# A change to a kernel

A Trainium2 kernel in raw Bass. Each change is traced through the code before it is run; then its result is given, and at the end why.

## The inputs

From the reference program:

~~~python
D_MODEL = 2048
BATCH = 1
SEQ = 256
DEPTH = 1
MIX_WIDTH = D_MODEL
HEAD_DIM = 128
ATTN_WIDTH = MIX_WIDTH // 2
ATTN_HEADS = ATTN_WIDTH // HEAD_DIM
POOL_WIDTH = MIX_WIDTH - ATTN_WIDTH
POOL_WINDOWS = (2, 4, 8, 16)
POOL_GROUPS = len(POOL_WINDOWS)
POOL_GROUP_WIDTH = POOL_WIDTH // POOL_GROUPS
IN_WIDTH = 3 * ATTN_WIDTH + POOL_WIDTH
MOBA_BLOCK = 256
MOBA_TOPK = 3
Q_CHUNK = 64
REL_BUCKETS = 32
REL_MAX_DIST = 1024
D_FF = 256 * ((8 * D_MODEL // 3 + 255) // 256)
CONV_WIDTH = 3
EPS = 1e-6
NEG = -1e30
DEPTH_2 = 2
N_META = 16
GRID_W = 64
EPS_2 = 1e-5
N_EVEN = (DEPTH_2 + 1) // 2
N_ODD = DEPTH_2 // 2
SSD_HEAD_DIM = 64
SSD_WIDTH = D_MODEL
SSD_HEADS = SSD_WIDTH // SSD_HEAD_DIM
SSD_GROUPS = 8
SSD_STATE = 128
SSD_GN = SSD_GROUPS * SSD_STATE
SSD_CONV = 5
SSD_CONV_CH = SSD_WIDTH + 2 * SSD_GN
CHUNK = 128
CONV_WIDTH_2 = D_MODEL
CONV_KERNEL = 31
IN_E = sum(IN_E_SIZES)
OUT_E = SSD_WIDTH + CONV_WIDTH_2
NA_HEAD_DIM = 64
NA_WIDTH = D_MODEL
NA_KH = 8
NA_KW = 16
def setup_inputs(seed=0):
    out = dict(first_inputs(seed))
    for name, value in second_inputs(seed + 1).items():
        if name != "x":
            out[name + "_2"] = value
    return out
def setup_inputs(seed=0):
    import zlib
    import numpy as np
    out = dict(_drawn_inputs(seed))
    spreads = {}
    factors = {'attn_norm_g': 3.832,
     'q_norm_g': 8.0,
     'k_norm_g': 8.0,
     'ffn_norm_g': 3.633,
     'conv_b': 7.642,
     'e_norm_g_2': 3.909,
     'e_conv_b_2': 3.938,
     'e_ssd_norm_g_2': 6.029,
     'e_dw_b_2': 8.0,
     'e_ln_g_2': 8.0,
     'e_ln_b_2': 8.0,
     'o_norm_g_2': 8.0,
     'o_rpb_2': 8.0,
     'final_norm_g_2': 22.183,
     'e_D_2': 64.0}
    for name, (base, spread) in spreads.items():
        noise = np.random.default_rng([zlib.crc32(name.encode()), seed]).standard_normal(out[name].shape)
        drawn = base * np.exp(spread * noise) if base else spread * noise
        out[name] = __import__('jax').numpy.asarray(drawn.astype(out[name].dtype))
    for name, factor in factors.items():
        out[name] = (out[name] * factor).astype(out[name].dtype)
    return out
~~~

## The kernel

This version passes the check below. Parts that the changes do not touch are left out, as marked.

~~~python
from contextlib import ExitStack
import concourse.bass as bass
import numpy as np
from concourse import mybir
P = 128
D = 2048
KT = D // P
META = 16
SEQ = 256
TOK = META + SEQ
HEADS = 8
FF = 5632
FT = FF // P
RING = 4
CW = 8 * P
# ... lines 16 to 21 left out
NK, NR, NC, NS = 176, 88, 40, 44
# ... lines 23 to 69 left out
def program(nc, io):
    ctx = ExitStack()
    with ctx:
# ... lines 73 to 82 left out
        whi = [at(f"whi{s}", CW, F32R) for s in range(RING)]
        wlo = [at(f"wlo{s}", CW, F32R) for s in range(RING)]
# ... lines 85 to 87 left out
        LINES = 3 * 16
        th, tl = xhl[:, LINES:LINES + KT * SEQ], xhl[:, LINES + KT * SEQ:LINES + 2 * KT * SEQ]
# ... lines 90 to 93 left out
        ident = at("ident", P)
# ... lines 95 to 106 left out
        fh, fl = fhl[:, LINES:LINES + FT * SEQ], fhl[:, LINES + FT * SEQ:LINES + 2 * FT * SEQ]
# ... lines 108 to 168 left out
        oh, ol = ohl[:, LINES:LINES + KT * SEQ], ohl[:, LINES + KT * SEQ:LINES + 2 * KT * SEQ]
# ... lines 170 to 173 left out
        kt_ = at("kt", 4 * 72, F32, n0 + 7168)
# ... lines 175 to 188 left out
        bank = [ctx.enter_context(nc.psum_tensor(f"bank{n}", [P, 512], F32)) for n in range(8)]
# ... lines 190 to 235 left out
        def tok(t, k, i, per, off, n, wide=TOK):
            if isinstance(i, int):
                o = (per * i + k) * wide + off
                return t[:, o:o + n]
            return t[:, bass.ds(i * (per * wide) + (k * wide + off), n)]
# ... lines 241 to 254 left out
        def _(sp):
# ... lines 256 to 262 left out
            def stream(phase, weights, tiles, per_tile, width=CW, first_tile=0):
                n, chunks, _ = PHASES[phase]
                def body(i):
                    for j in range(chunks):
                        c = j % per_tile
                        wide = min(width, weights.shape[2] - c * width)
                        load(phase, i, j, weights, tiles, first_tile + j // per_tile, c * width, wide)
# ... lines 270 to 291 left out
            sp.dma_start(ident[:, :], io["c_ident"]).then_inc(sem("consts_in"), 16)
# ... lines 293 to 359 left out
        def _(pool):
# ... lines 361 to 443 left out
            def split(phase, i, j, lead=LEAD):
                s = (j + lead) % RING
                pool.wait_ge(sem("hi_done"), chunk(phase, i, j) + (lead + 1))
                nc.gpsimd.tensor_tensor(wlo[s][:, :], raw[s][:, :], whi[s][:, :].bitcast(F32),
# ... lines 448 to 478 left out
        def _(act):
# ... lines 480 to 489 left out
            def split(phase, i, j, lead=LEAD):
# ... lines 491 to 493 left out
                A.copy(whi[s][:, :], raw[s][:, :]).then_inc(sem("hi_done"), 1)
# ... lines 495 to 538 left out
            def first_hi(j):
                act.wait_ge(sem(f"raw_in{j}"), 16)
                A.copy(whi[j][:, :], raw[j][:, :]).then_inc(sem("hi_done"), 1)
            def scaled_hi(q):
                act.wait_ge(sem(f"x_in{q}"), 16)
                for n in range(XPARTS[q], XPARTS[q + 1]):
                    A.activation(th[:, n * SEQ:n * SEQ + SEQ], x[:, n * TOK + META:n * TOK + TOK], ACT.Identity,
# ... lines 546 to 551 left out
            A.copy(whi[0][:, 0:2 * P], raw[0][:, 0:2 * P]).then_inc(sem("hi_first"), 1)
# ... lines 553 to 555 left out
            A.copy(whi[0][:, 2 * P:CW], raw[0][:, 2 * P:CW]).then_inc(sem("hi_done"), 1)
# ... lines 557 to 586 left out
            def pool_hi(g):
                act.wait_ge(sem("pool_mm"), g + 1)
                for half in range(2):
                    n = 2 * g + half
                    ins = A.activation(fh[:, (8 + n) * SEQ:(9 + n) * SEQ],
# ... lines 592 to 881 left out
        def _(pe):
            T = nc.tensor
# ... lines 884 to 888 left out
            def product(phase, i, j, k, mh, ml, kts, width, off, n, start, stop, to=None, done=True):
# ... lines 890 to 894 left out
                for n_, kt in enumerate(kts):
                    r, o = kt % (4 if phase == "dt" else 8), kt * width + off
                    wh, wl = whi[s][:, r * P:r * P + P], wlo[s][:, r * P:r * P + P]
                    head, last = start and n_ == 0, stop and n_ == len(kts) - 1
                    to_, xh_, xl_ = (by_lines(a) for a in (out, mh[:, o:o + n], ml[:, o:o + n]))
                    T.matmul(to_, wh, xh_, start=head, stop=False)
                    T.matmul(to_, wh, xl_, start=False, stop=False)
                    ins = T.matmul(to_, wl, xh_, start=False, stop=last)
# ... lines 903 to 908 left out
            def stream_t(phase, i, j):
                product(phase, i, j, j // 2, th, tl, ktiles(j), SEQ, 0, SEQ, j % 2 == 0, j % 2 == 1)
            def norm(n, cols=TOK):
                T.matmul(bank[2][:, 0:cols], ones[:, :], acc[:, 0:cols], start=True,
                         stop=True).then_inc(sem("ss_done"), 1)
            def restart():
                for n in range(2):
                    T.transpose(bank[5][:, n * P:n * P + P], ident[:, :], ident[:, :])
            def pin_product(j, n, kts, done=True):
                product("pin", j // 4, j % 4, n % 2, th, tl, kts, SEQ, 0, SEQ, kts[0] == 0, kts[-1] == 15,
                        pin_bank[n], done)
            pe.wait_ge(sem("lo_first"), 1)
            for kt in range(8):
                pe.wait_ge(sem("xs_ready"), kt + 1)
                if kt < 2:
                    wh, wl = whi[0][:, kt * P:kt * P + P], wlo[0][:, kt * P:kt * P + P]
                    o = kt * SEQ
                    T.matmul(bank[0][:, 0:SEQ], wh, th[:, o:o + SEQ], start=kt == 0, stop=False)
                    T.matmul(bank[0][:, 0:SEQ], wh, tl[:, o:o + SEQ], start=False, stop=False)
                    T.matmul(bank[0][:, 0:SEQ], wl, th[:, o:o + SEQ], start=False, stop=False)
                else:
                    pin_product(0, 0, (kt,), kt == 7)
            for n in range(1, 4):
                pin_product(n, n, range(8))
            for kt in range(8, 16):
                pe.wait_ge(sem("xs_ready"), kt + 1)
                pin_product(4, 0, (kt,), kt == 15)
            pe.wait_ge(sem("onehot_in"), 16)
            o_ = VECS["rel"][0]
            T.matmul(bank[6][0:HEADS, 0:384], vec[0:33, o_:o_ + HEADS], onehot[0:33, :], start=True,
# ... lines 939 to 950 left out
            def scores(h):
                pe.wait_ge(sem("qkn_ready"), h)
                T.matmul(bank[3][:, 0:P], qkn[:, 0:P], qkn[:, SEQ:SEQ + P], start=True, stop=False)
                T.matmul(bank[3][:, P:384], qkn[:, P:SEQ], qkn[:, SEQ:2 * SEQ], start=False,
                         stop=True).then_inc(sem("scores_done"), 1)
            def turn_probs(h):
                pe.wait_ge(sem("p_ready"), h)
                for n in range(3):
                    ins = T.transpose(bank[5][:, n * P:n * P + P],
                                      sc[:, (0, P, 2 * P)[n]:(0, P, 2 * P)[n] + P], ident[:, :])
                ins.then_inc(sem("pt_done"), 1)
            def values(h):
                pe.wait_ge(sem("pts_ready"), h)
                pe.wait_ge(sem("vr_ready"), h)
                T.matmul(bank[4][:, 0:SEQ], vr[:, 0:P], pts[:, 0:SEQ], start=True, stop=False)
                T.matmul(bank[4][:, P:SEQ], vr[:, P:2 * P], pts[:, SEQ:384], start=False,
                         stop=True).then_inc(sem("pv_done"), 1)
            def turn_values(h, i, k):
                pe.wait_ge(sem("bank_free"), tile("qkv", i, k) + 3)
                for n in range(2):
                    ins = T.transpose(bank[6][:, n * P:n * P + P], vt[:, n * P:n * P + P], ident[:, :])
                ins.then_inc(sem("vtr_done"), 1)
            def pooling(g):
# ... lines 974 to 976 left out
                for half in range(2):
                    for kc in range(2):
                        o = (g % 2 * 2 + kc) * SEQ + half * P
                        m = (2 * g + kc) * TOK + META
                        ins = T.matmul(bank[7][:, half * SEQ:half * SEQ + SEQ], poolw[g // 2][:, o:o + P],
                                       praw[:, m:m + SEQ], start=kc == 0, stop=kc == 1)
                ins.then_inc(sem("pool_mm"), 1)
            def qkv(i, before=True, pooled=False):
                for j in range(12):
# ... lines 986 to 992 left out
                    if jj == 4:
                        pe.wait_ge(sem("sqq_ready"), i * 2 + (m + 1))
                        T.matmul(bank[2][:, :], ones[:, :], sqq[:, :], start=True,
# ... lines 996 to 1007 left out
            def mixing(n, part, kts, out=None, start=False, stop=False, done=True):
                product("mix", part, n, n % 2, fh, fl, kts, SEQ, 0, SEQ, start, stop, out, done)
# ... lines 1010 to 1029 left out
            for j in range(4):
                if j % 2 == 0:
                    pe.wait_ge(sem("bank_free"), tile("mix", 2, j // 2) - 1)
                product("mix", 2, j, j // 2, fh, fl, ktiles(j), SEQ, 0, SEQ, j % 2 == 0, j % 2 == 1)
            with pe.Fori(3, 8) as i:
                for j in range(4):
                    if j % 2 == 0:
                        pe.wait_ge(sem("bank_free"), tile("mix", i, j // 2) + 1)
                    product("mix", i, j, j // 2, fh, fl, ktiles(j), SEQ, 0, SEQ, j % 2 == 0, j % 2 == 1)
# ... lines 1039 to 1055 left out
            def down(i, again=False):
                for j in range(12):
                    kts = ktiles(j, 6, FT)
                    pe.wait_ge(sem("f_ready"), kts[-1] + 1)
                    product("down", i, j, j // 6, fh, fl, kts, SEQ, 0, SEQ, j % 6 == 0, j % 6 == 5)
# ... lines 1061 to 1075 left out
            for d in range(2):
                for n, from_ in enumerate(BLOCKS[d]):
                    o = (3 * d + n) * 64
                    T.transpose(bank[3][0:BK[n], o:o + 64], dtx[0:64, from_:from_ + BK[n]], ident[0:64, 0:64])
                    ins = T.transpose(bank[4][0:BK[n], o:o + 64], acs[0:64, from_:from_ + BK[n]],
                                      ident[0:64, 0:64])
            ins.then_inc(sem("dt_turned"), 1)
            stream_x("xbc", 0, 7)
            def similarity(S):
                pe.wait_ge(sem("cx_ready"), S.at(4, 2))
                b_, c_ = cx[S.add % 2][0], cx[S.add % 2][1]
                for d in range(2):
                    for n, (rows, o, w_) in enumerate(SEGS):
                        s_, t0 = BLOCKS[d][n], FROM[d][n]
                        ins = T.matmul(bank[6 + d][0:rows, o:o + w_], b_[:, s_:s_ + rows], c_[:, t0:t0 + w_],
                                       start=True, stop=True)
                ins.then_inc(sem("cb_done"), 1)
            def turning(S):
                pe.wait_ge(sem("cx_ready"), S.at(4, 4))
                pe.wait_ge(sem("masked"), S.at(1, 1))
                for d in range(2):
                    for k in range(2):
                        x_ = cx[S.add % 2][2 + k]
                        for n in range(2):
                            T.transpose(bank[4 + d][:, n * SEQ + k * P:n * SEQ + k * P + P],
                                        x_[:, BLOCKS[d][n]:BLOCKS[d][n] + P], ident[:, :])
                        o = d * SEQ + k * P
                        ins = T.transpose(bank[6][0:16, o:o + P], x_[:, BLOCKS[d][2]:BLOCKS[d][2] + 16],
                                          ident[:, :])
                ins.then_inc(sem("xt_done"), 1)
            def outputs(S, v):
# ... lines 1107 to 1111 left out
                for n, (_, o, w_) in enumerate(SEGS):
                    for h in range(2):
                        c, t0 = n * SEQ + k * P + 64 * h, FROM[d][n]
                        ins = T.matmul(bank[2 + k][64 * h:64 * h + 64, t0:t0 + w_], xr[d][:, c:c + 64],
# ... lines 1116 to 1167 left out
            def outa(i, begin=False, spread=False):
                for j in range(8):
# ... lines 1170 to 1177 left out
                    if begin and j == 3:
                        pe.wait_ge(sem("lsum_ready"), 1)
                        T.matmul(mean, ones[:, :], lsum[:, :], start=True,
                                 stop=True).then_inc(sem("mean_done"), 1)
                    if spread and j == 3:
                        pe.wait_ge(sem("lacc_ready"), 1)
                        T.matmul(bank[2][:, 0:TOK], ones[:, :], lacc[:, :], start=True,
# ... lines 1185 to 1194 left out
            def nscores(i):
                pe.wait_ge(sem("bank_free"), tile("na", i, 0) + 2)
                for b_ in range(2):
                    for h in range(2):
                        keys = kt_[64 * h:64 * h + 64, :].rearrange("p (r n) -> p r n", r=4)[:, :, 28 * b_:28 * b_ + NS]
                        out = bank[3 + 2 * b_ + h][:, 0:NK].rearrange("p (r n) -> p r n", r=4)
                        T.matmul(out, qt[64 * h:64 * h + 64, b_ * P:b_ * P + P], keys, start=True,
                                 stop=True).then_inc(sem("nscores_done"), 1)
            def nturn(i):
                pe.wait_ge(sem("np_ready"), i * 4)
                for h in range(2):
                    for b_ in range(2):
                        p_ = nsc[2 * b_ + h]
                        for n in range(2):
                            o = n * SEQ + b_ * P
                            ins = T.transpose(bank[3 + 2 * h][0:NR, o:o + P], p_[:, n * NR:n * NR + NR], ident[:, :])
                    ins.then_inc(sem("npt_done"), 1)
            def nvalues(i, back=0):
                pe.wait_ge(sem("nps_ready"), i * 2 - back * 2)
                pe.wait_ge(sem("nvr_ready"), i - back)
                for b_ in range(2):
                    for n in range(2):
                        for h in range(2):
                            c = (2 * b_ + n) * P + 64 * h
                            ins = T.matmul(bank[7][64 * h:64 * h + 64, b_ * P:b_ * P + P], nvr[0:NR, c:c + 64],
# ... lines 1220 to 1222 left out
            def nvturn():
                for n in range(4):
                    ins = T.transpose(bank[2][0:NR, n * P:n * P + P], nvt[:, n * NR:n * NR + NR], ident[:, :])
# ... lines 1226 to 1242 left out
                        nturn(i)
            na(0, False)
            na(1, True, False)
            with pe.Fori(2, NPAIR) as i:
                na(i, True)
            def projecting(n, n_tile, kts, start=False, stop=False, done=True):
                product("naout", n // 4, n % 4, n_tile % 2, oh, ol, kts, SEQ, 0, SEQ, start, stop,
                        {2: bank[2], 3: bank[3]}.get(n_tile), done)
            pe.wait_ge(sem("o_ready"), 8)
            pe.wait_ge(sem("bank_free"), tile("naout", 0, 0) + 1)
            projecting(0, 0, range(8), start=True)
            nvalues(NPAIR, 1)
            nscores(NPAIR)
            nvturn()
            pe.wait_ge(sem("bank_free"), tile("naout", 0, 1) + 1)
            projecting(1, 1, range(8), start=True)
            pe.wait_ge(sem("nvr_ready"), NPAIR)
            projecting(2, 2, range(8), start=True)
            nturn(NPAIR)
            pe.wait_ge(sem("o_ready"), 15)
            projecting(3, 0, range(8, 15), done=False)
            nvalues(NPAIR)
            projecting(4, 1, range(8, 15), done=False)
            projecting(5, 2, range(8, 15), done=False)
            pe.wait_ge(sem("o_ready"), 16)
            for n in range(3):
                projecting(3 + n, n, (15,), stop=True)
            projecting(6, 3, range(8), start=True)
            projecting(7, 3, range(8, 16), stop=True)
            for j in range(4):
                if j % 2 == 0:
                    pe.wait_ge(sem("bank_free"), tile("naout", 2, j // 2) - 1)
                product("naout", 2, j, j // 2, oh, ol, ktiles(j), SEQ, 0, SEQ, j % 2 == 0, j % 2 == 1)
                if j == 0:
                    restart()
            def last_products(i, last=False):
                for j in range(4):
                    if j % 2 == 0:
                        pe.wait_ge(sem("bank_free"), tile("naout", i, j // 2) + 1)
                    if last and j == 3:
                        pe.wait_ge(sem("acc_done"), 2 + 95)
                        T.matmul(bank[2][:, META:TOK], ones[:, :], acc[:, META:TOK], start=True, stop=False)
                    product("naout", i, j, j // 2, oh, ol, ktiles(j), SEQ, 0, SEQ, j % 2 == 0,
                            j % 2 == 1)
            with pe.Fori(3, 5) as i:
                last_products(i)
            restart()
            with pe.Fori(5, 7) as i:
                last_products(i)
            last_products(7, last=True)
            pe.wait_ge(sem("sq_done"), 96)
            T.matmul(bank[2][:, META:TOK], ones[:, :], sq[:, TOK + META:2 * TOK], start=False,
                     stop=True).then_inc(sem("ss_done"), 1)
            def shaped(ap, dims):
                return bass.AP(tensor=ap.tensor, offset=ap.offset, ap=[ap.ap[0]] + dims)
            def unread(n, a_, b_, order=(0, 1, 2), dims=None, cols=P, stride=None, fresh=True):
                if fresh:
                    for m in range(2):
                        T.transpose(bank[5][:, m * P:m * P + P], ident[:, :], ident[:, :])
                step = stride or (512 if n > 320 else 320)
                for kt in range(16):
                    r, s = kt % 8, kt // 8
                    wh, wl = whi[s][:, r * P:r * P + cols], wlo[s][:, r * P:r * P + cols]
                    oh_, ol_ = r * step + 16 * a_, 8 * step + r % 4 * step + 16 * b_
                    mh_, ml_, to_ = xhl[:, oh_:oh_ + n], xhl[:, ol_:ol_ + n], bank[5][0:cols, 0:n]
                    if dims:
                        mh_, ml_, to_ = (shaped(t, dims) for t in (mh_, ml_, to_))
                    for k in order:
                        w_, m_ = ((wh, mh_), (wh, ml_), (wl, mh_))[k]
                        T.matmul(to_, w_, m_, start=kt == 0 and k == order[0], stop=kt == 15 and k == order[-1])
            by17 = [[4, 4], [16, 17], [1, 4]]
            for a_ in range(4):
                for b_ in range(4):
                    unread(TOK, a_, b_)
            for a_ in range(4):
                unread(TOK, a_, a_, dims=by17)
                unread(TOK, a_, (a_ + 1) % 4, dims=by17)
            for a_ in range(4):
                for d_ in range(3):
                    unread(SEQ, a_, (a_ + d_) % 4)
# ... lines 1323 to 1335 stand in the diff
        def _(dve):
            V = nc.vector
            ch = Chain(dve, "vector_steps")
            dve.sem_inc(sem("lo_done"), RING)
            dve.sem_inc(sem("bank_free"), 2)
            dve.sem_inc(sem("acc_done"), 2)
            dve.sem_inc(sem("ln_acc"), 2)
            dve.sem_inc(sem("btm_free"), 1)
            def split(phase, i, j, lead=LEAD):
                s = (j + lead) % RING
                dve.wait_ge(sem("hi_done"), chunk(phase, i, j) + (lead + 1))
                V.tensor_tensor(wlo[s][:, :], raw[s][:, :], whi[s][:, :].bitcast(F32),
                                SUB).then_inc(sem("lo_done"), 1)
            def freed(phase, i, k, ins):
                ins.then_inc(sem("bank_free"), 1)
                dve.wait_ge(sem("bank_free"), tile(phase, i, k) + 3)
            def scaled(phase, i, j, k, out, r, n=TOK, roff=0):
                wait_chunk_done(dve, phase, i, j)
                freed(phase, i, k, V.tensor_tensor(out, pbank(phase, k)[:, 0:n],
                                                   r[:, roff:roff + n], MUL))
            def both(src, hi_, lo_, gain):
                ch.link(V.tensor_scalar(hi_, src, gain, None, MUL))
                return V.scalar_tensor_tensor(out=lo_, in0=src, scalar=gain, in1=hi_.bitcast(F32),
                                              op0=MUL, op1=SUB)
            def both_of(src, hi_, lo_):
                ch.link(V.tensor_scalar(hi_, src, 1.0, None, MUL))
                return V.tensor_tensor(lo_, src, hi_.bitcast(F32), SUB)
            def add_square(k, n):
                dve.wait_ge(sem("sq_done"), n + 1)
                dve.wait_ge(sem("acc_done"), n + 2)
                V.tensor_tensor(acc[:, :], acc[:, :], sq[:, k * TOK:k * TOK + TOK],
                                ADD).then_inc(sem("acc_done"), 1)
            def newton(out, var, r0, t):
                ch.link(V.tensor_tensor(t, r0, r0, MUL))
                ch.link(V.scalar_tensor_tensor(out=t, in0=t, scalar=-0.5, in1=var, op0=MUL, op1=MUL))
                ch.link(V.scalar_tensor_tensor(out=out, in0=t, scalar=1.5, in1=r0, op0=ADD, op1=MUL))
            def norm_begin(n, e, from_=0):
                dve.wait_ge(sem("ln_done"), n + 1)
                V.tensor_scalar(nv[:, from_:TOK], bank[2][:, from_:TOK], 1.0 / D, e, MUL,
                                ADD).then_inc(sem("nv_ready"), 1)
            def norm_end(n, out, from_=0):
                dve.wait_ge(sem("nv_ready"), n + 1)
                dve.wait_ge(sem("r0_ready"), n + 1)
                newton(out[:, from_:TOK], nv[:, from_:TOK], nt[:, from_:TOK], acc[:, from_:TOK])
            def norm(n, out, e, from_=0):
                norm_begin(n, e, from_)
                norm_end(n, out, from_)
            V.memset(eps[:, 0:1], EPS1)
            V.memset(eps[:, 1:2], EPS2)
            V.memset(ones[:, :], 1.0).then_inc(sem("ones_ready"), 1)
            def first_lo(j):
                dve.wait_ge(sem("hi_done"), j + 1)
                V.tensor_tensor(wlo[j][:, :], raw[j][:, :], whi[j][:, :].bitcast(F32),
                                SUB).then_inc(sem("lo_done"), 1)
            def scaled_lo(q):
                dve.wait_ge(sem(f"x_in{q}"), 16)
                for n in range(XPARTS[q], XPARTS[q + 1]):
                    o = slice(n * SEQ, n * SEQ + SEQ)
                    dve.wait_ge(sem("xh_ready"), n + 1)
                    V.scalar_tensor_tensor(out=tl[:, o], in0=x[:, n * TOK + META:n * TOK + TOK],
                                           scalar=vcol("g_attn", n), in1=th[:, o].bitcast(F32), op0=MUL,
                                           op1=SUB).then_inc(sem("xs_ready"), 1)
            def pin(n):
                wait_chunk_done(dve, "pin", *((1, n) if n < 4 else (n // 2, n % 2 * 2 + 1)))
                freed("pin", n // 2, n % 2, V.tensor_tensor(
                    praw[:, n * TOK + META:n * TOK + TOK], pin_bank[n][:, 0:SEQ], rs[0][:, META:TOK], MUL))
            dve.wait_ge(sem("hi_first"), 1)
            V.tensor_tensor(wlo[0][:, 0:2 * P], raw[0][:, 0:2 * P], whi[0][:, 0:2 * P].bitcast(F32),
                            SUB).then_inc(sem("lo_first"), 1)
            dve.wait_ge(sem("vec_in"), 16)
            scaled_lo(0)
            dve.wait_ge(sem("hi_done"), 1)
            V.tensor_tensor(wlo[0][:, 2 * P:CW], raw[0][:, 2 * P:CW], whi[0][:, 2 * P:CW].bitcast(F32),
                            SUB).then_inc(sem("lo_done"), 1)
            scaled_lo(1)
            scaled_lo(2)
            for j in range(1, 4):
                first_lo(j)
            scaled_lo(3)
            scaled_lo(4)
# ... lines 1416 to 1469 left out
            def head_out(h):
                dve.wait_ge(sem("pv_done"), h)
                o = slice((h - 1) * SEQ, h * SEQ) if isinstance(h, int) else bass.ds(h * SEQ - SEQ, SEQ)
                both_of(bank[4][:, 0:SEQ], fh[:, o], fl[:, o]).then_inc(sem("y_ready"), 1)
# ... lines 1474 to 1489 left out
            def pool_low(g):
                dve.wait_ge(sem("pool_hi"), g + 1)
                for half in range(2):
                    n = 2 * g + half
                    o = slice((8 + n) * SEQ, (9 + n) * SEQ)
                    ins = V.scalar_tensor_tensor(out=fl[:, o], in0=bank[7][:, half * SEQ:half * SEQ + SEQ],
                                                 scalar=vcol("pool_scale", n), in1=fh[:, o].bitcast(F32),
# ... lines 1497 to 1548 left out
            def residual(phase, ph, off, n, gain=None):
# ... lines 1550 to 1554 left out
                def landed(i, j, k, from_, ready):
# ... lines 1556 to 1558 left out
                    if phase == "mix":
                        both(xt, tok(th, k, i, 2, 0, SEQ, SEQ), tok(tl, k, i, 2, 0, SEQ, SEQ),
# ... lines 1561 to 1627 left out
            def up(i, last=False):
# ... lines 1629 to 1641 left out
                both_of(cg[:, :], tok(fh, 0, i, 1, 0, SEQ, SEQ),
                        tok(fl, 0, i, 1, 0, SEQ, SEQ)).then_inc(sem("f_ready"), 1)
# ... lines 1644 to 1971 left out
            def pair_out(i, back=0):
# ... lines 1973 to 1976 left out
                both_of(no[:, :], oh[:, o], ol[:, o]).then_inc(sem("o_ready"), 1)
# ... lines 1978 to 1982 left out
            def view(ap, dims):
                return bass.AP(tensor=ap.tensor, offset=ap.offset, ap=[ap.ap[0]] + dims)
            def keyed(i, j, k, to, r_):
                wait_chunk_done(dve, "na", i, j)
                from_ = pbank("na", k)
                if to is nvt:
                    meta, rows, dims = [[216, 2], [NS, 4], [1, 4]], [[172, 2], [NS, 4], [1, NC]], [[24, 2], [64, 4], [1, NC]]
                else:
                    meta, rows, dims = [[68, 2], [72, 4], [1, 4]], [[72, 4], [1, 64]], [[64, 4], [1, 64]]
                twice = [[0, 2], [4, 4], [1, 4]]
                V.tensor_tensor(view(to[:, 0:META], meta), view(from_[:, 0:META], twice), view(r_[:, 0:META], twice), MUL)
                freed("na", i, k, V.tensor_tensor(view(to[:, 4:TOK], rows), view(from_[:, META:TOK], dims),
                                                  view(r_[:, META:TOK], dims), MUL))
# ... lines 1996 to 2056 left out
def _cols(a):
    if a.ndim == 1:
        return a.reshape(-1, P).T
# ... lines 2060 to 2064 left out
def _layout(i):
# ... lines 2066 to 2075 left out
    rel = _rows(np.concatenate([i["rel_bias"].T, np.ones((1, HEADS), f)], axis=0))
# ... lines 2077 to 2145 left out
~~~

## The check

Each version is built for the chip and then run in the instruction-level simulator with its race detector on. The run must end, and the outputs must be finite and agree with the reference within bounds. A version can fail by a data race, a semaphore race, a deadlock, NaN or inf, wrong values, a read of memory that it has not written, or a refusal by the build. The simulator fills memory that was never written with NaN and refuses most reads of bytes that still belong to an earlier tile. The race detector takes semaphore waits and drains, with what follows from them, as order. Queue order serves between TensorE's matmuls and transposes, except in the row-tile case below; on another engine it does not order a compute instruction's write after an earlier compute instruction's read, whatever the distance. It also counts as data races, when nothing orders them, two engines on one PSUM bank and 32-partition quadrant, reads included; two matmuls from different row tiles of one tiling mode into one bank and quadrant; and two Pool instructions in which different Q7 cores both read or both write the same 16 partitions, the cores being counted from each operand's start partition. A wait on an engine's compute instruction covers its earlier compute instructions. Most reads of SBUF or PSUM bytes last written under another tensor's name are refused, padding included.

## Change 1, to the kernel above

~~~diff
--- before.py
+++ after.py
@@ -1323,13 +1323,34 @@
             unread(SEQ, 3, 3, fresh=False)
             unread(P, 3, 3)
             unread(384, 3, 3)
-            unread(496, 3, 3)
+            unread(512, 3, 3)
             unread(SEQ, 3, 3, cols=64)
             for a_, b_ in ((3, 3), (0, 1), (3, 0), (1, 0)):
                 unread(TOK, a_, b_, order=(1, 0, 2))
-            for dims in ([[8, 2], [16, 16], [1, 8]], [[4, 4], [16, 16], [1, 4]], [[2, 8], [16, 16], [1, 2]],
+            for dims in ([[8, 2], [16, 16], [1, 8]], [[4, 4], [16, 16], [1, 4]],
                          [[16, 2], [32, 8], [1, 16]], [[16, 4], [64, 4], [1, 16]]):
                 unread(SEQ, 3, 3, dims=dims)
+            def as_in_stage(h_, l_, turns, wide=0):
+                for m in range(turns):
+                    T.transpose(bank[5][:, 0:P], ident[:, :], ident[:, :])
+                for kt in range(16):
+                    r, s, o = kt % 8, kt // 8, kt * SEQ
+                    wh, wl = whi[s][:, r * P:r * P + P], wlo[s][:, r * P:r * P + P]
+                    if wide:
+                        T.matmul(bank[5][:, :], wh, h_[:, r * 512:r * 512 + 512], start=kt == 0, stop=False)
+                        T.matmul(bank[5][:, 0:SEQ], wl, h_[:, r * 512:r * 512 + SEQ], start=False, stop=kt == 15)
+                    else:
+                        T.matmul(bank[5][:, 0:SEQ], wh, h_[:, o:o + SEQ], start=kt == 0, stop=False)
+                        T.matmul(bank[5][:, 0:SEQ], wh, l_[:, o:o + SEQ], start=False, stop=False)
+                        T.matmul(bank[5][:, 0:SEQ], wl, h_[:, o:o + SEQ], start=False, stop=kt == 15)
+            for turns in (2, 0, 1, 3, 4, 8):
+                as_in_stage(oh, ol, turns)
+            for turns in (2, 0, 1, 3):
+                as_in_stage(th, tl, turns)
+            for turns in (2, 1):
+                as_in_stage(fh, fl, turns)
+            as_in_stage(th, tl, 2, wide=1)
+            as_in_stage(oh, ol, 1, wide=1)
             for kt in range(24):
                 T.matmul(bank[5][:, 0:SEQ], tri[:, 0:P], tri[:, SEQ:2 * SEQ], start=kt == 0, stop=kt == 23)
         @block.vector
~~~

### Trace

1. The hunk, in order.
- `unread(496, 3, 3)` becomes `unread(512, 3, 3)`: more columns of `xhl` and all of bank 5.
- The `[[2, 8], [16, 16], [1, 2]]` entry leaves the `dims` loop: one pass fewer.
- `as_in_stage(h_, l_, turns, wide=0)` is new: `ident` transposes into `bank[5][:, 0:P]`, then 16 k-tiles of matmuls from `whi`/`wlo` slots 0 and 1 and an activation pair, into bank 5.
- Its calls: six with `oh, ol`, four with `th, tl`, two with `fh, fl`, then one wide with `th` and one wide with `oh`.
- No semaphore is added or removed. The `tri` loop after it is unchanged.

2. `unread(512, 3, 3)`. The step is 512 since 512 > 320. The largest high operand starts at `7*512 + 48 = 3632` and ends at 4144. The largest low operand starts at `8*512 + 3*512 + 48 = 5680` and ends at 6192. `tl` ends at `LINES + 2*KT*SEQ = 48 + 8192 = 8240`, so `xhl` reaches at least that far and the access is in bounds. The output `bank[5][0:128, 0:512]` is 2048 bytes, one bank, and 512 moving columns are the limit the Trainium skill's TensorE page allows. The former 496 already read to column 6176, so 16 columns are new, and they lie inside `tl`. This closes.

3. The dropped `dims` entry. It carried no increment and no wait, and nothing downstream reads a count of it. Bank 5 of the next call starts with its own `start`. This closes.

4. Could `as_in_stage` itself be illegal? At kt = 0: r = 0, s = 0, o = 0; the weights are `whi[0][:, 0:128]`, moving operand `h_[:, 0:256]`. At kt = 9: r = 1, s = 1, o = 2304; `whi[1][:, 128:256]`. At kt = 15: r = 7, s = 1, o = 3840, so `h_[:, 3840:4096]`. For `th` and `oh` that is exactly the end of `KT * SEQ = 4096`; for `fh`, whose width is `FT * SEQ = 11264`, it is the first 16 of 44 tiles. All are SBUF operands with a PSUM output of 256 fp32. Legal.

5. Accumulation flags. Does `turns = 0` leave a stale group? Each pass before it ends with its `stop`, and kt = 0 issues `start=True` on columns 0:256, which by the PSUM page clears the bank's bits and overwrites, so every turn count works. In the wide form the start covers all 512 columns at kt = 0, the `wl` matmul then adds on 0:256, and `stop` falls on that half only. The PSUM page says `last_mm` has no observable effect. The following call begins with a transpose or a new start. Values in bank 5 are dropped in any case, so a wrong sum there cannot reach an output.

6. Bank 5 and engine order. All accesses are full 128-row products by TensorE, so queue order serves. Does another engine still touch bank 5? The `unread` calls before this hunk already write columns 0 to 512 or 0 to 496 of it without a new wait, and the bank conflict rule goes by bank and quadrant, so an additional TensorE write there has no new partner unless another engine comes to bank 5 later. The last printed use by consumers is `nturn`/`nscores` (banks 3 to 6). PE then reaches `pe.wait_ge(sem("sq_done"), 96)`, behind all the naout evacuation. Closed on those lines.

7. `whi`/`wlo` slots 0 and 1. They are read after the last chunks, as `unread` reads them: columns r*128 to r*128+128 of both slots. The final `product("naout", 7, j, ...)` consumed slots 0 and 1 on this queue. No new bytes here.

8. `oh, ol`. `pe.wait_ge(sem("o_ready"), 16)` stands before `projecting(3 + n, n, (15,), stop=True)`, and `both_of(no[:, :], oh[:, o], ol[:, o]).then_inc(sem("o_ready"), 1)` writes them. `last_products` reads all 16 tiles of both under the same name until the end. Whether a later final-norm buffer lies over `ohl` is in lines left out.

9. `th, tl`. The bytes belong to `xhl`, which the `unread` calls already read up to column 6192. The new part is 6192 to 8240 of `tl`. The first block writes all of `tl` (`scaled_lo`: `n*SEQ` for each n), under the name `xhl`. No printed line puts another tensor on it.

10. `fh, fl`. These belong to `fhl`. Printed writers: `head_out` (tiles 0 to 7), `pool_low` (8 to 15), then `up` with `tok(fh, 0, i, 1, 0, SEQ, SEQ)`. All are in the first block; printed readers end at `down`. Question: do those bytes still belong to `fhl` at the end of the kernel, after the SSD and neighbourhood-attention stages?

11. Space, per partition. `whi` and `wlo`: 8 × 1024 × 4 = 32768. `raw`, four slots that feed them: 16384. `xhl`: at least 8240 × 4 = 32960. `fhl`: (48 + 2 × 11264) × 4 = 90304. `ohl`: 32960. `x`, 16 × 272 × 4 = 17408. The sum is at least 222784 bytes, above the roughly 208 KiB = 212992 that the SBUF page gives as usable, before `praw`, `sc`, `qkn`, `cx`, `xr`, `sq`, `acc` and the constants. So something overlays something.

12. Which pair can overlap? `xhl` is live beside `fhl` (mix reads `fh` while its residual writes `th`), and beside `ohl` (the na products stream `xh` and `xl` while `pair_out` fills `oh`). `x` and the ring live throughout. That leaves `fhl`, dead after `down`, as the place for later-stage tensors. `kt_ = at("kt", 4 * 72, F32, n0 + 7168)` shows explicit placement from a base `n0`.

13. Does the overlay meet the bytes read? The new reads take `fhl` columns 48 to 4144 (bytes 192 to 16576) and 11312 to 15408 (bytes 45248 to 61632). `OUT_E` is 4096, 32 tiles; kept as high and low parts at `TOK` width they need 32 × 272 × 2 × 4 = 69632 bytes. Outside the ring, `raw`, `x`, `xhl` and `fhl` at most about 23,000 bytes remain, much of it taken by constants and work tensors. So tens of KiB of later tensors must lie in the `fhl` span, and `ohl` too. The untouched gaps are 28672 bytes each. The exact offsets are in lines left out, so the hit is strongly indicated, not shown byte by byte.

14. Consequence: `as_in_stage(fh, fl, 2)` reads, at kt = 0, bytes 192 to 1216 of `fhl`, and by kt = 15 both ranges. If any was last written as an SSD or attention tensor, the read under the name `fhl` is refused. If such a tensor were still being written then, a race would be possible too, but ownership is likely the earlier trouble.

15. Weighing. Flags, bounds, bank 5 and the weight slots close; `oh` is supported by `last_products`, `th` by the existing `xhl` reads. The riskiest access is `as_in_stage(fh, fl, turns)`, reading a tensor dead since the first block in a memory too full to have kept it. It would be met on every schedule. The forecast is a refused read of bytes that another tensor now owns; the remaining chance is that the hidden offsets leave those tiles alone.

Verdict before the run: it reads memory that it has not written, or goes out of bounds (chance of passing: 25 in 100).

### Result

The version read memory that it had not written, or went out of bounds.

~~~text
RuntimeError: Attempt to read data for sbuf tensor fhl_76 (id: 33) accessed memory that's potentially conflicting with
  - ohl_156 (line 81, 
~~~

## Trying a fix

Steps 13 and 14 found this. The read under `fhl_76` (id 33) comes from `as_in_stage(fh, fl, turns)`; `ohl_156`, to which line 81 belongs, is the new owner; the message is cut after it. The two passes need operands still owned, such as `th` and `ol`.

~~~diff
--- before.py
+++ after.py
@@ -1349,5 +1349,5 @@
                 as_in_stage(th, tl, turns)
             for turns in (2, 1):
-                as_in_stage(fh, fl, turns)
+                as_in_stage(th, ol, turns)
             as_in_stage(th, tl, 2, wide=1)
             as_in_stage(oh, ol, 1, wide=1)
~~~

The two passes stay, with the same turns and matmul count, and read only `th` and `ol`, which the passes queued before them on TensorE already read in full. No count or space changes. The wide passes stay within columns 0 to 4096 of `th` and `oh`. What remains is a second fault that the stop hid: a race on the upper part of `tl` or on bank 5 with a left-out line. Chance of passing: 83 in 100.

The patched version passed the check.

The run confirms that the read under `fhl` was the fault and that the two passes may take `th` and `ol`; the patched version was not run on a chip. No second fault showed. Where `ohl` lies over `fhl` is set in lines left out; the overlap is known from the message. The patch cures the fault and adds no order. It gives up the `fh` and `fl` operands. Running those passes behind `down`, while the tiles are live, would be another place, but the weight slots there belong to the running stream.

## Why change 1 failed

The deciding rule comes from the check: most reads of bytes last written under another tensor's name are refused, and the read of these matmuls is among them. Waiting longer cannot help, since bytes of `fhl` that the read names already belong to another tensor by then. Before the change these lines were protected because `unread` takes its moving operands from `xhl` alone.

On a chip the matmuls would likely write sums into bank 5 that no printed line reads afterwards, so only the checker objects (not run).

The trace in hindsight. Steps 11 to 14 decided it. The run's message settles step 13's open doubt about whether the `fhl` span was reused.

Step 2 is false in "16 columns are new, and they lie inside `tl`": against the 496 call each of 8 high and 4 low ranges gains 16, so 192 columns, 128 in `th` and 64 in `tl`. Step 6 is false in "before this hunk already write columns 0 to 512": the widest `unread` before the change was 496. It also calls `nturn` and `nscores` consumers: both are TensorE writers, and no printed line names a reader of bank 5. Step 4 is false in "All are SBUF operands with a PSUM output of 256 fp32": in the wide form the first matmul of each k-tile writes 512, which still fits one bank. Step 10's list of printed writers is incomplete: it leaves out `pool_hi`, which writes tiles 8 to 15 of `fh`, while `pool_low` writes only `fl`.

Step 13 left the offsets open and guessed at how the `OUT_E` tiles are stored. The patched version's pass settles the `oh` and `th` doubts of steps 8 and 9 for the simulator.

To carry over. When added work reads a buffer from an earlier stage, check by the placement offsets whether a tensor written since lies on the bytes read. Where the offsets are not at hand, add up the per-partition bytes of everything live by then: if a later tensor cannot fit beside that buffer, the buffer's bytes have probably changed owner. A sum that fits proves nothing, since tensors placed by offset may overlap anyway.
